# A change to a kernel

A Trainium2 kernel in raw Bass. Each change is traced through the code before it is run; then its result is given, and at the end why.

## The inputs

From the reference program:

~~~python
D_MODEL = 1024
BATCH = 1
SEQ = 512
DEPTH = 2
DEC_BATCH = 8
DEC_SEQ = 4
PAST_LEN = 2048
PAGE_SIZE = 128
N_MIXERS = 2
N_LRU_LAYERS = (DEPTH + 1) // 2
N_SWA_LAYERS = DEPTH // 2
D_RNN = D_MODEL
LRU_BLOCKS = 8
LRU_BLOCK = D_RNN // LRU_BLOCKS
CONV_W = 4
LRU_C = 8.0
N_HEADS = 16
HEAD_DIM = 64
N_KV_HEADS = 2
GROUP = N_HEADS // N_KV_HEADS
WINDOW = 128
BLK = WINDOW
QKV_DIM = (N_HEADS + 2 * N_KV_HEADS) * HEAD_DIM
D_FF = 4 * D_MODEL
ALPHA = (2.0 * DEPTH) ** 0.25
BETA = (8.0 * DEPTH) ** -0.25
LN_EPS = 1e-5
kernel_name = 'hybrid_rglru_swa_sink_decoder_step'
~~~

The reference program's inputs, by name, type and shape:

~~~text
x_prompt: float32 [1, 512, 1024]
x_sample: float32 [8, 4, 1024]
state_lru_h: float32 [1, 8, 1024]
state_lru_conv: float32 [1, 8, 3, 1024]
cache_swa_k: float32 [1, 8, 128, 2, 64]
cache_swa_v: float32 [1, 8, 128, 2, 64]
lru_w_x: float32 [1, 1024, 1024]
lru_b_x: float32 [1, 1024]
lru_w_y: float32 [1, 1024, 1024]
lru_b_y: float32 [1, 1024]
lru_conv_w: float32 [1, 4, 1024]
lru_conv_b: float32 [1, 1024]
lru_w_ga: float32 [1, 8, 128, 128]
lru_b_ga: float32 [1, 8, 128]
lru_w_gi: float32 [1, 8, 128, 128]
lru_b_gi: float32 [1, 8, 128]
lru_lam: float32 [1, 1024]
lru_w_out: float32 [1, 1024, 1024]
lru_b_out: float32 [1, 1024]
swa_w_qkv: float32 [1, 1024, 1280]
swa_b_qkv: float32 [1, 1280]
swa_sinks: float32 [1, 16]
swa_w_o: float32 [1, 1024, 1024]
swa_b_o: float32 [1, 1024]
mlp_w_up: float32 [2, 1024, 4096]
mlp_w_down: float32 [2, 4096, 1024]
ln1_g: float32 [2, 1024]
ln1_b: float32 [2, 1024]
ln2_g: float32 [2, 1024]
ln2_b: float32 [2, 1024]
~~~

## The kernel

This version passes the check below. Parts that the changes do not touch are left out, as marked.

~~~python
import numpy as np
import concourse.bass as bass
from concourse import mybir
from contextlib import ExitStack
F32 = mybir.dt.float32
F32R = mybir.dt.float32r
ALU = mybir.AluOpType
ACT = mybir.ActivationFunctionType
AX = mybir.AxisListType
D = 1024
SEQ, DEC_B, DEC_T = 512, 8, 4
NS = DEC_B * DEC_T
TOK = SEQ + NS
KT = D // 128
DFF = 4 * D
CHUNKS = DFF // 512
# ... lines 17 to 23 left out
HALF = [(0, 256), (256, TOK - 256)]
HW = TOK - 256
BW = TOK // 2
# ... lines 27 to 38 left out
def tile_pos(L, h, m):
    return 16 * L + 8 * h + m
# ... lines 41 to 71 left out
def build(nc, xp_t, xs_t, vec, w_y, w_x, w_ga, w_gi, w_out, w_qkv, w_o, w_up, w_down,
          ck_t, cache_k, cache_v, y_t, small, k_p, v_p, k_s, v_s):
    ctx = ExitStack()
    with ctx:
# ... lines 76 to 88 left out
        x_hi = place("x_hi", [128, KT, TOK], F32R)
        x_lo = place("x_lo", [128, KT, TOK], F32R)
        m_hi = place("m_hi", [128, KT, TOK], F32R)
        m_lo = place("m_lo", [128, KT, TOK], F32R)
        acc = place("acc", [128, KT, TOK], F32)
# ... lines 94 to 96 left out
        xc_hi = place("xc_hi", [128, 2, HW], F32R)
        xc_lo = place("xc_lo", [128, 2, HW], F32R)
        top[0] = t_at["gate_hi"] + 8 * HW * 4 + 4096
        ones = place("ones", [128, 128], F32)
# ... lines 101 to 103 left out
        z = place("z", [128, 2, 2, HW], F32)
        sq = place("sq", [128, 2, HW], F32)
        th_r = place("th_r", [128, 2, HW], F32)
        xc_at = place("xc_even", [128, 2, HW], F32)
        th_g = place("th_g", [128, 2, HW], F32)
        decay = place("decay", [128, 2, HW], F32)
        u = place("u", [128, 2, 3 + 256], F32)
        us = place("us", [128, 2, DEC_B, 3 + DEC_T], F32)
        sums = [[place("sum_a", [128, HW], F32, t_at["z"]), place("sumsq_a", [128, HW], F32, t_at["z"] + 4 * HW)],
                [place("sum_b", [128, HW], F32), place("sumsq_b", [128, HW], F32)]]
        sqt = place("sqt", [128, 2, HW], F32, t_at["sq"])
        red_lo = place("red_lo", [128, 2, HW], F32R)
        red_hi = place("red_hi", [128, 2, HW], F32R, t_at["u"])
        ones_r = place("ones_r", [128, 128], F32R, t_at["gate_hi"] + 12800)
        xc = [xc_at, place("xc_odd", [128, 2, HW], F32, t_at["sum_b"])]
        mean = place("mean", [128, HW], F32, t_at["th_r"])
        rstd = place("rstd", [128, HW], F32, t_at["th_r"] + 4 * HW)
        msq = place("msq", [128, HW], F32, t_at["decay"])
        relu = place("relu", [128, 2, HW], F32, t_at["xc_even"])
        h_sq = place("h_sq", [128, 2, HW], F32, t_at["th_g"])
# ... lines 124 to 132 left out
        m_half = 4 * TOK * 4
# ... lines 134 to 150 left out
        first_raw = place("first_raw", [128, 1024], F32, t_at["gate_hi"] + 8 * HW * 4)
        assert t_at["red_lo"] + 8 * HW == t_at["sum_b"] + 16 * HW
# ... lines 153 to 155 left out
        v_t = place("v_t", [128, TOK], F32, t_at["m_lo"] + m_half)
        k_t = place("k_t", [128, TOK], F32, t_at["m_lo"] + m_half + 4 * TOK)
        v_tok = place("v_tok", [128, NB, 128], F32, t_at["m_lo"] + m_half + 8 * TOK)
        k_tok = place("k_tok", [128, 128], F32, t_at["m_lo"] + m_half + 8 * TOK + 2048)
        kv_new = place("kv_new", [NS, 2, 128], F32, t_at["m_lo"] + m_half + 8 * TOK + 2560)
# ... lines 161 to 163 left out
        sqt_late = place("sqt_late", [128, 2, HW], F32, t_at["z"] + 8 * HW)
# ... lines 165 to 173 left out
        bank = ctx.enter_context(nc.psum_tensor("bank", [128, BANKS, 512], F32))
        def sem(name):
            return ctx.enter_context(nc.semaphore(name))
# ... lines 177 to 193 left out
        s_sqt, s_s1, s_s2 = sem("square_ready"), sem("sum_added"), sem("square_added")
        s_redhi, s_redlo, s_ones = sem("sum_hi_done"), sem("sum_lo_done"), sem("ones_rounded")
        s_var, s_std = sem("variance_ready"), sem("deviation_ready")
        s_xhat, s_y, s_ylo, s_res = sem("normed"), sem("y_ready"), sem("y_lo_done"), sem("residual_done")
        s_yout = [sem("y_out_even"), sem("y_out_odd")]
        s_hhi, s_hsq, s_hlo = sem("hidden_hi"), sem("hidden_sq"), sem("hidden_lo")
        s_xu, s_xd = sem("up_chain_base_arrived"), sem("down_chain_base_arrived")
        s_yin, s_zin = sem("corner_block_arrived"), sem("side_block_arrived")
        s_base, s_first = sem("first_chunk_base_arrived"), sem("first_chunk_added")
        s_ux, s_dx = sem("up_chain_added"), sem("down_chain_added")
        s_uy, s_dy = sem("up_corner_added"), sem("down_corner_added")
        s_up, s_dn = sem("up_product_tile_done"), sem("down_product_pair_done")
        s_keep, s_comb = sem("product_kept"), sem("product_combined")
        s_relu, s_sqd = sem("hidden_rectified"), sem("hidden_squared")
        s_ghi, s_glo, s_gsum = sem("part_hi_done"), sem("part_lo_done"), sem("part_sum_ready")
        s_acc = sem("down_pair_added")
        s_ssum = sem("token_sum_ready")
        s_scaled = sem("residual_scaled")
        s_shi, s_slo = sem("token_sum_hi_done"), sem("token_sum_lo_done")
        s_cache = sem("cache_loaded")
        s_tok = sem("token_major_transposed")
        s_tokc = sem("token_major_copied")
        s_sc, s_sm, s_max = sem("scores_done"), sem("scores_masked"), sem("max_ready")
        s_exp, s_den, s_nrm = sem("exp_done"), sem("denominators_ready"), sem("probs_normed")
        s_pt, s_pt_read = sem("probs_transposed"), sem("probs_t_copied")
# ... lines 219 to 226 stand in the diff
        def turned(l, b):
            return (b + mark[("first", l)] - 4) % BANKS
        def before(l, c):
            return (CHUNKS - 2) * l + c - 1
        def turn_of(l, c):
            return 2 * l + (c > 0)
        def V(name, a=0, n=1):
            at = VEC[name][0]
            return vecs[:, at + a:at + a + n]
        reader = []
        mark = {}
        special = {}
        def plan(name, who, banks=()):
            mark[name] = len(reader)
            for k, b in enumerate(banks):
                special[len(reader) + k] = b
            reader.extend(who)
        def bank_of(n):
            return special[n] if n in special else n % BANKS
        def used_before(n):
            return max(k for k in range(n) if bank_of(k) == bank_of(n))
        for s in range(8):
            plan(("x", s), "AA")
            if s:
                plan(("gate", s - 1), "AAAA")
# ... lines 252 to 260 left out
        def plan_mlp(l):
            plan(("ln", 2 * l, 1), "AV")
            plan(("first", l), "A" * 4 + "V" * 8 + "A" * 4 + "V" * 8)
# ... lines 264 to 266 left out
        def chunk_unit(l, c, at):
            if c == 0:
                return mark[("first", l)] + at
# ... lines 270 to 286 left out
        PV, FILL, SCORE, TRANS = (ab[0], ab[3]), ab[1:3], ab[4:6], ab[6:8]
# ... lines 288 to 296 left out
        mean_bank, column_bank, square_bank, root_bank = (bank_of(unit_of("down", 3, 1, m)) for m in range(4))
# ... lines 298 to 372 left out
        def raw_ready(l, c, k, i=0):
# ... lines 374 to 377 left out
            on, each, base = {U11: (s_xu, 16, 16 * (6 * l + c)), D11: (s_xd, 16, 16 * (7 * l + c + 1)),
# ... lines 379 to 384 left out
            return on, i * each + base
# ... lines 386 to 470 left out
        def mixed(o, dst):
            T = TILES[o]
            src = bank[:, PV[o % 2], 0:256]
            if T < 16:
                n, i = T // 4, 2 * (T % 4)
                return (dst[:, i:i + 2, WIN * n:WIN * n + WIN],
                        src.rearrange("p (i q) -> p i q", i=2))
            return (dst[:, :, SEQ:TOK].rearrange("p i (b t) -> p b i t", t=DEC_T),
                    src.rearrange("p (b i t) -> p b i t", b=DEC_B, i=KT))
# ... lines 480 to 491 left out
        def _(sp):
            def put(st, src):
                n = int(np.prod(src.shape[1:]))
                dst = stage[:, st, 0:n]
                if len(src.shape) == 3:
                    dst = dst.rearrange("p (k c) -> p k c", k=src.shape[1])
                sp.dma_start(dst, src).then_inc(s_arrived[st], 16)
            def load(j, src):
                if emptied[j] is not None:
                    sp.wait_ge(s_wlo, emptied[j] + 1)
                put(where[j][0], src)
# ... lines 503 to 508 left out
            def bring(l, c, k, on, src, after):
                sp.wait_ge(*after)
                sp.dma_start(raw_of(l, c, k), src).then_inc(on, 16)
# ... lines 512 to 553 left out
            def load_x(k):
                sp.dma_start(acc[:, 2 * k:2 * k + 2, 0:256],
# ... lines 556 to 564 left out
            for p in range(4):
                if p == 0:
                    sp.dma_start(acc[:, :, 256:512],
                                 xp_t[:, 256:512].rearrange("(k p) t -> p k t", p=128)).then_inc(s_xb, 16)
                    sp.dma_start(acc[:, :, 512:TOK], xs_t.rearrange("(k p) t -> p k t", p=128)).then_inc(s_xb, 16)
# ... lines 570 to 596 left out
            for k in range(KT):
                sp.wait_ge(s_yout[k % 2], k // 2 + 1)
                sp.dma_start(y_t[128 * k:128 * k + 128, c0:c0 + n], acc[:, k, c0:c0 + n]).then_inc(s_out, 16)
            c0, n = HALF[1]
            for t in range(4):
                sp.wait_ge(s_yout[0], 4 + t + 1)
                sp.wait_ge(*((s_yout[1], 4 + t + 1) if t < 2 else (s_yfin, t - 1)))
                sp.dma_start(y_t[256 * t:256 * t + 256, c0:c0 + n].rearrange("(k p) c -> p k c", p=128),
                             acc[:, 2 * t:2 * t + 2, c0:c0 + n]).then_inc(s_out, 16)
# ... lines 606 to 616 left out
        def _(act):
# ... lines 618 to 623 left out
            def split(js):
                for j in js:
# ... lines 626 to 632 left out
                    A(hi, raw, ACT.Copy).then_inc(s_whi, 1)
            def split_in(l, c, k, i=0):
                act.wait_ge(*raw_ready(l, c, k, i))
                act.wait_ge(*slot_free(l, c, k, i))
                A(w_hi[:, slot_of(l, k), :], raw_of(l, c, k), ACT.Copy).then_inc(s_whi, 1)
            def slab_in(l, k):
# ... lines 639 to 642 left out
                A(w_hi[:, w % SLOTS, :], stage[:, st, :], ACT.Copy).then_inc(s_whi, 1)
# ... lines 644 to 646 left out
            def x_split(h, ks=range(4)):
                c0, n = HALF[h]
                for k in ks:
# ... lines 650 to 653 left out
                    A(x_hi[:, 2 * k:2 * k + 2, c0:c0 + n], acc[:, 2 * k:2 * k + 2, c0:c0 + n], ACT.Copy)\
# ... lines 655 to 693 left out
            def chain_hi(s):
                p, (c0, n) = s // 2, HALF[s % 2]
                act.wait_ge(s_p, s + 1)
                A(m_hi[:, 2 * p:2 * p + 2, c0:c0 + n], z[:, s % 2, :, :n], ACT.Copy).then_inc(s_phi, 1)
            def copy_u(s, t):
                p, h = s // 2, s % 2
                n = HALF[h][1]
                src = unit(mark[("x", s)] + t)
                if h == 1:
                    ordered(A(us[:, t, :, 3:], src[:, 256:n].rearrange("p (b t) -> p b t", t=DEC_T),
                              ACT.Identity, bias=V("b_x", 2 * p + t)))
                A(u[:, t, 3:3 + 256], src[:, 0:256], ACT.Identity, bias=V("b_x", 2 * p + t)).then_inc(s_evA, 1)
# ... lines 706 to 709 left out
            def gelu_in(t):
                A(z[:, 1, t, :], unit(mark[("y", 7)] + t)[:, :HW], ACT.Identity, bias=V("b_y", 6 + t))\
                    .then_inc(s_evA, 1)
            for s in range(8):
# ... lines 714 to 743 left out
                A(xc_hi[:, :, :n], xc[s % 2][:, :, :n], ACT.Copy).then_inc(s_xchi, 1)
# ... lines 745 to 760 left out
            def square(L, h, m):
                c0, n = HALF[h]
                pos = tile_pos(L, h, m)
                act.wait_ge(s_evV, read_by(unit_of("down" if L % 2 else "o", L, h, m) + 1, "V"))
                if pos >= 2:
                    act.wait_ge(s_s2, pos - 1)
                A((sqt_late if L == 2 else sqt)[:, pos % 2, :n], acc[:, m, c0:c0 + n], ACT.Square).then_inc(s_sqt, 1)
# ... lines 768 to 771 left out
            A(z[:, 1, :, :HW], z[:, 1, :, :HW], ACT.Gelu_apprx_tanh).then_inc(s_gelu, 1)
# ... lines 773 to 775 left out
            def norm_stats(L, h):
# ... lines 777 to 779 left out
                if idx:
                    act.wait_ge(s_xhat, 4 * idx)
                A(mean[:, :n], unit(m0)[:, :n], ACT.Copy).then_inc(s_evA, 1)
                act.wait_ge(s_var, idx + 1)
                A(rstd[:, :n], msq[:, :n], ACT.Sqrt).then_inc(s_std, 1)
            def sum_hi(L, h, part):
                _, n = HALF[h]
                no = sum_no(L, h, part)
                act.wait_ge((s_s1, s_s2)[part], tile_pos(L, h, 7) + 1)
# ... lines 789 to 791 left out
                A(red_hi[:, part, :n], sums[h][part][:, :n], ACT.Copy).then_inc(s_redhi, 1)
            def norm_apply(L, h, beside=lambda t: None):
                c0, n = HALF[h]
                idx = 2 * L + h
                for k in range(KT):
                    act.wait_ge(s_xhat, 4 * idx + k // 2 + 1)
                    g, b = V("ln_g", L * KT + k), V("ln_b", L * KT + k)
                    xhat = acc[:, k, c0:c0 + n]
# ... lines 800 to 835 left out
            def token_sum(l, n, hi, raw):
                act.wait_ge(s_ssum, 4 * l + n)
                A(hi, raw, ACT.Copy).then_inc(s_shi, 1)
            def keep(l, c, i, j, t, b, dst, sign=1.0):
                act.wait_ge(*up_done(l, c, j, t, i))
                A(dst, bank[:, turned(l, b + t), 0:dst.shape[1]], ACT.Copy, scale=sign).then_inc(s_keep, 1)
# ... lines 842 to 853 left out
            def part_hi(l, c, i, k):
                act.wait_ge(*summed(l, c, k, i))
                A(parts_of[l][k][0][:, :, :], raw_part(k), ACT.Copy).then_inc(s_ghi, 1)
            def chunk(l, c, i=0):
                first, last = c == 1, c == CHUNKS - 2
# ... lines 859 to 862 left out
                if first:
# ... lines 864 to 866 left out
                if first:
# ... lines 868 to 912 left out
            def scale_residual(l, h):
# ... lines 914 to 918 left out
                for t in range(4):
                    a = acc[:, 2 * t:2 * t + 2, c0:c0 + n]
                    A(a, a, ACT.Copy, scale=ALPHA).then_inc(s_scaled, 1)
# ... lines 922 to 973 left out
            def qkv(g, h, ts=range(4)):
                c0, n = HALF[h]
                for t in ts:
                    i = 4 * g + t
                    src = unit(qkv_unit(g, h, t))[:, :n]
                    if i < 2:
                        A((k_t if i == 0 else v_t)[:, c0:c0 + n], src, ACT.Identity, bias=V("b_qkv", i))\
                            .then_inc(s_evA, 1)
                    else:
                        bq = dv[:, 4, i - 2:i - 1]
                        if h == 1:
                            ordered(A(q_s[:, :, i - 2, :], src[:, 256:n].rearrange("p (b t) -> p b t", t=DEC_T),
                                      ACT.Identity, bias=bq, scale=HD ** -0.5))
                        A(q_tile(i - 2)[:, c0:c0 + 256], src[:, 0:256], ACT.Identity, bias=bq, scale=HD ** -0.5)\
# ... lines 988 to 1003 left out
            def take_transposes(o):
# ... lines 1005 to 1007 left out
                ins = A(probs_t[:, o % 2, 0, :], bank[:, TRANS[0], :], ACT.Copy)
                if step_width(TILES[o]) > WIN:
                    ordered(ins)
                    rows = NS if TILES[o] == 16 else 128
                    ins = A(probs_t[0:rows, o % 2, 1, :], bank[0:rows, TRANS[1], :], ACT.Copy)
                ins.then_inc(s_pt_read, 1)
            def take_mixed(o):
                act.wait_ge(s_pv, o + 1)
                dst, src = mixed(o, x_hi)
                A(dst, src, ACT.Copy).then_inc(s_ohi, 1)
# ... lines 1018 to 1032 left out
            A(v_tok[:, :, :], bank[:, FILL[0], :].rearrange("p (n d) -> p n d", n=NB), ACT.Copy).then_inc(s_tokc, 1)
            act.wait_ge(s_tok, 2)
            A(k_tok[:, :], bank[:, FILL[1], 0:128], ACT.Copy).then_inc(s_tokc, 1)
            A(kv_new[:, :, :], bank[0:NS, FILL[1], 128:384].rearrange("p (n d) -> p n d", n=2), ACT.Copy)\
                .then_inc(s_tokc, 1)
            qkv(2, 0, [1])
            split([oj + 1])
            take_mixed(0)
            for o in range(2, 17):
                take_transposes(o)
                if w_o_slab(o) is not None:
                    split([w_o_slab(o)])
                if o + 2 < 17:
                    exponentials(o + 2)
                if o in (2, 3):
                    qkv(1, 1, [o])
                elif o in (5, 6):
                    qkv(2, 1, [o - 5])
                if o == DEC:
                    act.wait_ge(s_rows, 1)
                    A(rows16[:, :, :, :], bank[:, PV[o % 2], 0:256].rearrange("p (v b d) -> p v b d", v=2, b=2),
                      ACT.Copy).then_inc(s_rowsc, 1)
                for v in mixed_now(o):
                    take_mixed(v)
                if late_now(o) is not None:
# ... lines 1058 to 1063 stand in the diff
            A(fin[:, 4:7], fin[:, 4:7], ACT.Sqrt).then_inc(s_finstd, 1)
            for k in range(0, KT, 2):
                act.wait_ge(s_xhat, 4 * 7 + k // 2 + 1)
                a = acc[:, k, 256:TOK]
                A(a, a, ACT.Identity, bias=V("ln_b", 3 * KT + k), scale=V("ln_g", 3 * KT + k)).then_inc(s_yout[0], 1)
        @block.vector
        def _(dve):
            vt = nc.vector
            seq = [0]
            def ordered(ins):
                seq[0] += 1
                ins.then_inc(s_seqV, 1)
                dve.wait_ge(s_seqV, seq[0])
            def split(js):
                for j in js:
                    hi, lo, raw = split_targets(j)
                    dve.wait_ge(s_whi, j + 1)
                    vt.tensor_tensor(lo, raw, hi.bitcast(F32), ALU.subtract).then_inc(s_wlo, 1)
            def split_in(l, c, k, i=0):
                s = slot_of(l, k)
                dve.wait_ge(s_whi, i * SPLITS + (round_at[(l, c, k)] + 1))
                vt.tensor_tensor(w_lo[:, s, :], raw_of(l, c, k), w_hi[:, s, :].bitcast(F32), ALU.subtract)\
                    .then_inc(s_wlo, 1)
            def slab_in(l, k):
                st, s = up_slab_at[l][k][0], (job_at[("chunk", l, CHUNKS - 1)][1] + k) % SLOTS
                dve.wait_ge(s_whi, round_at[(l, CHUNKS - 1, k)] + 1)
                vt.tensor_tensor(w_lo[:, s, :], stage[:, st, :], w_hi[:, s, :].bitcast(F32), ALU.subtract)\
# ... lines 1091 to 1093 left out
            def token_sums_12(l):
                hi, lo = first_block(0)
                dve.wait_ge(s_y, 8 * (4 * l + 1) + 8)
                vt.tensor_tensor(raw_a[:, :, :], acc[:, 0:4, BW:TOK], acc[:, 4:8, BW:TOK], ALU.subtract).then_inc(s_ssum, 1)
                dve.wait_ge(s_ylo, 8 * (4 * l + 1) + 8)
                dve.wait_ge(s_ssum, 4 * l + 1)
                ordered(vt.tensor_tensor(raw_b[:, :, :], raw_a[:, :, :], hi, ALU.subtract))
                vt.tensor_tensor(raw_b[:, :, :], raw_b[:, :, :], lo, ALU.subtract).then_inc(s_ssum, 1)
            def token_sum_3(l, part):
                hi, lo = first_block(0)
                if part == 0:
                    dve.wait_ge(s_slo, 4 * l + 1)
                    seq[0] += 1
                    vt.tensor_tensor(raw_a[:, :, :], hi, acc[:, 0:4, BW:TOK], ALU.subtract).then_inc(s_seqV, 1)
                else:
                    dve.wait_ge(s_seqV, seq[0])
# ... lines 1110 to 1115 left out
            def token_lo(l, n, lo, hi, raw):
                dve.wait_ge(s_shi, 4 * l + n)
                vt.tensor_tensor(lo, raw, hi.bitcast(F32), ALU.subtract).then_inc(s_slo, 1)
# ... lines 1119 to 1121 left out
            def x_split(h, ks=range(4)):
                c0, n = HALF[h]
                for k in ks:
                    dve.wait_ge(s_xhi, 4 * h + k + 1)
                    vt.tensor_tensor(x_lo[:, 2 * k:2 * k + 2, c0:c0 + n], acc[:, 2 * k:2 * k + 2, c0:c0 + n],
                                     x_hi[:, 2 * k:2 * k + 2, c0:c0 + n].bitcast(F32), ALU.subtract).then_inc(s_xlo, 1)
            vt.memset(ones[:, :], 1.0 / D).then_inc(s_const, 1)
# ... lines 1129 to 1161 left out
            def halo(s):
# ... lines 1163 to 1167 left out
                else:
                    at = VEC["conv_state"][0] + 2 * p * DEC_B * 3
                    state = vecs[:, at:at + 2 * DEC_B * 3].rearrange("p (t b k) -> p t b k", t=2, b=DEC_B)
                    for t in range(2):
                        seq[0] += 1
                        vt.tensor_copy(us[:, t, :, 0:3], state[:, t]).then_inc(s_seqV, 1)
# ... lines 1174 to 1179 left out
            def recur(s):
# ... lines 1181 to 1188 left out
                if h == 1:
                    first = slice(256, n, DEC_T)
                    h0 = V("h0", 2 * p * DEC_B, 2 * DEC_B).rearrange("p (t b) -> p t b", t=2)
                    t3 = tiny[:, 6:8, :]
                    ordered(vt.tensor_tensor(t3, decay[:, :, first], h0, ALU.mult))
                    ordered(vt.tensor_tensor(th_g[:, :, first], th_g[:, :, first], t3, ALU.add))
                    ordered(vt.memset(decay[:, :, first], 0.0))
# ... lines 1196 to 1202 left out
                for t in range(2):
                    m = 2 * p + t
                    seq[0] += 1
                    vt.tensor_copy(out_small[:, m, 0:1], th_r[:, t, 255:256]).then_inc(s_seqV, 1)
                    if h == 1:
                        seq[0] += 1
                        vt.tensor_copy(out_small[:, m, 1:9], th_r[:, t, 256 + DEC_T - 1:n:DEC_T]).then_inc(s_seqV, 1)
# ... lines 1210 to 1214 left out
            def conv_lo(s):
# ... lines 1216 to 1219 left out
                vt.tensor_tensor(xc_lo[:, :, :n], xc[s % 2][:, :, :n], xc_hi[:, :, :n].bitcast(F32), ALU.subtract)\
                    .then_inc(s_xclo, 1)
            def product_lo(s):
                p, (c0, n) = s // 2, HALF[s % 2]
                dve.wait_ge(s_phi, s + 1)
                vt.tensor_tensor(m_lo[:, 2 * p:2 * p + 2, c0:c0 + n], z[:, s % 2, :, :n],
                                 m_hi[:, 2 * p:2 * p + 2, c0:c0 + n].bitcast(F32), ALU.subtract).then_inc(s_plo, 1)
# ... lines 1227 to 1230 left out
            for s in range(8):
# ... lines 1232 to 1241 left out
                for k in range(CONV):
                    for t in range(2):
# ... lines 1244 to 1250 left out
                        if h == 1:
                            seq[0] += 1
                            ins.then_inc(s_seqV, 1)
# ... lines 1254 to 1260 left out
                        else:
                            seq[0] += 1
                            ins.then_inc(s_seqV, 1)
                    if k < CONV - 1:
                        dve.wait_ge(s_seqV, seq[0])
                if h == 1:
                    for t in range(2):
# ... lines 1268 to 1270 left out
                        vt.tensor_copy(rows[:, 0, :], u[:, t, 256:259]).then_inc(s_seqV, 1)
                        vt.tensor_copy(rows[:, 1:9, :], us[:, t, :, DEC_T:DEC_T + 3]).then_inc(s_seqV, 1)
# ... lines 1273 to 1293 left out
            def tile_done(L, h, m, src, n_read):
# ... lines 1295 to 1297 left out
                vt.tensor_tensor(acc[:, m, c0:c0 + n], src[:, :n], acc[:, m, c0:c0 + n], ALU.add)\
                    .then_inc(s_evV, 1)
                pos = tile_pos(L, h, m)
# ... lines 1301 to 1306 left out
                if m == 0:
                    vt.tensor_copy(s1[:, :n], acc[:, m, c0:c0 + n]).then_inc(s_s1, 1)
                else:
                    vt.tensor_tensor(s1[:, :n], acc[:, m, c0:c0 + n], s1[:, :n], ALU.add).then_inc(s_s1, 1)
            def norm_stats(L, h):
# ... lines 1312 to 1315 left out
                ordered(vt.tensor_tensor(msq[:, :n], mean[:, :n], mean[:, :n], ALU.mult))
                vt.tensor_tensor(msq[:, :n], unit(m0 + 1)[:, :n], msq[:, :n], ALU.subtract).then_inc(s_evV, 1)
                dve.wait_ge(s_evV, read_by(m0 + 2, "V"))
                vt.tensor_scalar(msq[:, :n], msq[:, :n], 0.0, EPS, ALU.max, ALU.add).then_inc(s_var, 1)
            def sum_lo(L, h, part):
# ... lines 1321 to 1325 left out
                vt.tensor_tensor(red_lo[:, part, :n], sums[h][part][:, :n], red_hi[:, part, :n].bitcast(F32),
                                 ALU.subtract).then_inc(s_redlo, 1)
            def norm_apply(L, h, after_low=lambda t: None, after_mult=lambda t: None, after_centre=lambda: None,
# ... lines 1329 to 1333 left out
                def wide(a):
                    return a[:, 0:n].rearrange("p (o n) -> p o n", o=1).broadcast_to([128, 2, n])
                def low(t):
# ... lines 1337 to 1339 left out
                    vt.tensor_tensor(pair(x_lo, t), pair(acc, t), pair(x_hi, t).bitcast(F32), ALU.subtract)\
                        .then_inc(s_ylo, 2)
                for t in range(4):
                    seq[0] += 1
                    vt.tensor_tensor(pair(acc, t), pair(acc, t), wide(mean), ALU.subtract).then_inc(s_seqV, 1)
# ... lines 1345 to 1348 left out
                for t in range(4):
                    vt.tensor_tensor(pair(acc, t), pair(acc, t), wide(rstd), ALU.mult).then_inc(s_xhat, 1)
# ... lines 1351 to 1377 left out
            def up(l, q, c=0):
# ... lines 1379 to 1387 left out
                vt.tensor_tensor(m_lo[:, q % 4, c0:c0 + n], h_sq[:, q % 2, :n],
                                 m_hi[:, q % 4, c0:c0 + n].bitcast(F32), ALU.subtract).then_inc(s_hlo, 1)
            def accumulate(l, m):
                c0, n = HALF[1]
                n0 = down_unit(l, 0, 1, m)
                a = acc[:, m, c0:c0 + n]
# ... lines 1394 to 1396 left out
            def accumulate_pair(l, h, m):
# ... lines 1398 to 1400 left out
                a = acc[:, m:m + 2, c0:c0 + n]
# ... lines 1402 to 1409 left out
            def part_lo(l, c, i, k):
# ... lines 1411 to 1414 left out
                vt.tensor_tensor(lo[:, :, :], raw_part(k), hi[:, :, :].bitcast(F32), ALU.subtract).then_inc(s_glo, 1)
            def part_sum(out, a, b, op):
                vt.tensor_tensor(out, a, b, op).then_inc(s_gsum, 1)
            def settle(l, c, i, j, p):
# ... lines 1419 to 1421 left out
                a = acc[:, m:m + 2, c0:c0 + n]
# ... lines 1423 to 1425 left out
                vt.tensor_tensor(a, a, bank[:, b0:b0 + 2, 0:n], ALU.subtract if j in (2, 4) else ALU.add)\
                    .then_inc(s_acc, 1)
            def chunk(l, c, i=0):
                first, last = c == 1, c == CHUNKS - 2
                split_in(l, c, D11, i)
                if first:
# ... lines 1432 to 1434 left out
                if first:
# ... lines 1436 to 1449 left out
                part_sum(h22[:, :, :], h21[:, :, :], h22[:, :, :], ALU.subtract)
# ... lines 1451 to 1453 left out
                part_sum(h21[:, :, :], h11[:, :, :], h21[:, :, :], ALU.subtract)
# ... lines 1455 to 1458 left out
                part_sum(h22[:, :, :], h22[:, :, :], h11[:, :, :], ALU.subtract)
# ... lines 1460 to 1494 left out
            def mlp(l):
# ... lines 1496 to 1540 left out
                vt.tensor_copy(ones_r[:, :], ones[:, :]).then_inc(s_ones, 1)
# ... lines 1542 to 1581 left out
            def mask_max(o):
# ... lines 1583 to 1589 left out
                vt.tensor_copy(probs[:, o % PROBS, :, w:w + 1], sink.rearrange("p (e c) -> p e c", c=1))\
                    .then_inc(s_seqV, 1)
                dve.wait_ge(s_sc, o + 1)
                pr = probs[:, o % PROBS, :, 0:w]
                src = bank[:, SCORE[0]:SCORE[0] + 2, :].rearrange("p v (i c) -> p (v i) c", i=2)[:, :, 0:w]
                if T < 16:
                    mk = V("mask", 2 * WIN - w, w).rearrange("p (o c) -> p o c", o=1).broadcast_to([128, 4, w])
                    vt.tensor_tensor(pr, src, mk, ALU.add).then_inc(s_sm, 1)
                else:
                    mk = V("mask_rows", 0, 2 * w).rearrange("p (b c) -> p b c", b=2)
                    for v in range(2):
                        ins = vt.tensor_tensor(pr[:, 2 * v:2 * v + 2, :], src[:, 2 * v:2 * v + 2, :], mk, ALU.add)
                        if v == 0:
                            seq[0] += 1
                            ins.then_inc(s_seqV, 1)
                    ins.then_inc(s_sm, 1)
                dve.wait_ge(s_sm, o + 1)
                dve.wait_ge(s_seqV, seq[0])
# ... lines 1608 to 1615 left out
            def mixed_lo(o):
                dve.wait_ge(s_ohi, o + 1)
                dst, src = mixed(o, x_lo)
                hi, _ = mixed(o, x_hi)
                vt.tensor_tensor(dst, src, hi.bitcast(F32), ALU.subtract).then_inc(s_olo, 1)
# ... lines 1621 to 1628 left out
            mask_max(4)
            denominators(3)
            mixed_lo(0)
            for o in range(2, 17):
                if o + 3 < 17:
                    mask_max(o + 3)
                if o == DEC - 3:
                    for v in mixed_now(o - 1):
                        mixed_lo(v)
                if late_now(o) is not None:
                    dve.wait_ge(s_res, 16)
                    add_tile("o", 2, 0, late_now(o))
                if o == DEC - 4:
                    continue
                if o + 2 < 17:
                    denominators(o + 2)
                for v in mixed_now(o):
                    mixed_lo(v)
            dve.wait_ge(s_wlo, job_at[("o", 1, 0)][0] + 8)
            tiles("o", 2, (), next_slabs(("mlp", 1)))
            mlp(1)
            def columns(t):
                return acc[:, 2 * t:2 * t + 2, 256:TOK]
            def spread(b):
                return bank[:, b, 0:HW].rearrange("p (o n) -> p o n", o=1).broadcast_to([128, 2, HW])
            def centre(t):
                dve.wait_ge(s_sqt, tile_pos(3, 1, 2 * t + 1) + 1)
                seq[0] += 1
# ... lines 1657 to 1663 stand in the diff
            vt.tensor_scalar(fin[:, 4:7], fin[:, 4:7], 0.0, EPS, ALU.max, ALU.add).then_inc(s_finvar, 1)
            dve.wait_ge(s_finstd, 1)
            ordered(vt.reciprocal(fin[:, 8:11], fin[:, 4:7]))
            vt.tensor_tensor(diag[:, :, :], V("ident", 0, 96)[0:96, :].rearrange("p (o n) -> p o n", o=1)
# ... lines 1668 to 1678 stand in the diff
                dve.wait_ge(s_xhat, 4 * 7 + k // 2 + 1)
                a = acc[:, k, 256:TOK]
                vt.tensor_scalar(a, a, V("ln_g", 3 * KT + k), V("ln_b", 3 * KT + k), ALU.mult, ALU.add)\
                  .then_inc(s_yfin, 1)
        @block.gpsimd
        def _(pool):
            pt = nc.gpsimd
            seq = [0]
            pool.wait_ge(s_vec, 16)
            def residual0(h, ks=range(KT)):
                c0, n = HALF[h]
                for k in ks:
                    pool.wait_ge(s_xlo, 4 * h + k // 2 + 1)
                    pt.tensor_scalar(acc[:, k, c0:c0 + n], acc[:, k, c0:c0 + n], ALPHA, V("b_out", k),
                                     ALU.mult, ALU.add).then_inc(s_res0, 1)
            residual0(0, range(6))
            def low_product(s):
                p, (c0, n) = s // 2, HALF[s % 2]
                pool.wait_ge(s_phi, s + 1)
                pt.tensor_tensor(m_lo[:, 2 * p:2 * p + 2, c0:c0 + n], z[:, s % 2, :, :n],
                                 m_hi[:, 2 * p:2 * p + 2, c0:c0 + n].bitcast(F32), ALU.subtract).then_inc(s_plo, 1)
            pool.wait_ge(s_xchi, 2)
            residual0(0, range(6, 8))
            for s in range(2, 6):
                pool.wait_ge(s_xchi, s + 1)
                residual0(1, range(2 * s - 4, 2 * s - 2))
            def add_square(L, h, m):
                _, n = HALF[h]
                pos = tile_pos(L, h, m)
                s2 = sums[h][1]
                squares = sqt_late if L == 2 else sqt
                pool.wait_ge(s_sqt, pos + 1)
                if pos:
                    pool.wait_ge(s_s2, pos)
                if m == 0:
                    pt.tensor_copy(s2[:, :n], squares[:, pos % 2, :n]).then_inc(s_s2, 1)
                else:
                    pt.tensor_tensor(s2[:, :n], squares[:, pos % 2, :n], s2[:, :n], ALU.add).then_inc(s_s2, 1)
            def residual(L, h):
                c0, n = HALF[h]
                idx = 2 * L + h
                for k in range(KT):
                    a = acc[:, k, c0:c0 + n]
                    if L == 1:
                        pool.wait_ge(s_ylo, 8 * 3 + (k + 1 if h else 2))
                        pt.tensor_scalar(a, a, ALPHA, V("b_o", k), ALU.mult, ALU.add).then_inc(s_res, 1)
                    elif k % 2:
                        pool.wait_ge(s_xhat, 4 * idx + k // 2 + 1)
                        pt.tensor_scalar(a, a, V("ln_g", L * KT + k), V("ln_b", L * KT + k), ALU.mult, ALU.add)\
# ... lines 1728 to 1733 left out
            def added(dst, src, done):
                pt.dma_start(dst, src, accum_op=ALU.add).then_inc(done, 16)
            def up_sum(l, c, k, row, col, on, after):
                pool.wait_ge(*after)
                added(raw_of(l, c, k), up_block(l, c, row, col), on)
            def down_sum(l, c, k, row, col, on, after):
                pool.wait_ge(*after)
                added(raw_of(l, c, k), down_block(l, c, row, col), on)
            def all_sums(l):
                up_sum(l, 1, UT1, 0, 1, s_ux, (s_xu, 16 * (6 * l + 1)))
                up_sum(l, 1, UT2, 0, 1, s_first, (s_base, 16 * (l + 1)))
                up_sum(l, 1, UT2, 1, 1, s_first, (s_first, 48 * l + 16))
                up_sum(l, 1, UT3, 0, 1, s_uy, split_done(l, 1, U22))
                for c in range(1, CHUNKS - 1):
                    up_sum(l, c, UT4, 1, 0, s_first if c == 1 else s_ux, split_done(l, c, UT2))
                    down_sum(l, c, DT1, 0, 1, s_dx, split_done(l, c, D11))
                    down_sum(l, c, DT2, 1, 1, s_dx, split_done(l, c, DT1))
                    down_sum(l, c, DT3, 0, 1, s_dy, split_done(l, c, D22))
                    if c < CHUNKS - 2:
                        up_sum(l, c + 1, UT1, 0, 1, s_ux, split_done(l, c + 1, U11))
                    down_sum(l, c, DT4, 1, 0, s_dx, split_done(l, c, DT2))
                    if c < CHUNKS - 2:
                        up_sum(l, c + 1, UT2, 1, 1, s_ux, split_done(l, c + 1, UT1))
                    if c < CHUNKS - 2:
                        up_sum(l, c + 1, UT3, 0, 1, s_uy, split_done(l, c + 1, U22))
            def mlp(l):
                L = 2 * l + 1
                if l:
                    all_sums(l)
                for m in range(KT):
                    add_square(L, 0, m)
                if l:
                    residual(L, 0)
# ... lines 1767 to 1772 stand in the diff
                        pt.tensor_scalar(a, a, V("ln_g", 3 * KT + k), V("ln_b", 3 * KT + k), ALU.mult, ALU.add)\
                          .then_inc(s_yout[1], 1)
                    return
                residual(L, 0)
                residual(L, 1)
            tiles(0)
            all_sums(0)
            pool.wait_ge(s_wlo, slabs_of(0, CHUNKS - 1) + 8)
            pool.wait_ge(*up_done(0, CHUNKS - 2, 6, 1))
            pool.dma_start(kc_t[:, :, :], ck_t).then_inc(s_cache, 16)
            pool.dma_start(vc[:, :, :], cache_v.rearrange("b s c -> s b c")).then_inc(s_cache, 16)
            pool.dma_start(k_s[:, 0:WIN - DEC_T, :], cache_k[:, DEC_T:WIN, :]).then_inc(s_kept, 16)
            pool.dma_start(v_s[:, 0:WIN - DEC_T, :], cache_v[:, DEC_T:WIN, :]).then_inc(s_kept, 16)
            pool.dma_start(small, out_small[:, :, :]).then_inc(s_kept, 16)
            mlp(0)
            def normalise(o):
                w = step_width(TILES[o])
                pool.wait_ge(s_den, o + 1)
                for e in range(4):
                    pr = probs[:, o % PROBS, e, 0:w]
                    pt.tensor_scalar(pr, pr, stat[:, o % 4, 6, e:e + 1], 1.0, ALU.mult, ALU.mult).then_inc(s_nrm, 1)
            def slab_lo(j):
                hi, lo, raw = split_targets(j)
                pool.wait_ge(s_whi, j + 1)
                pool.wait_ge(s_wlo, j)
                pt.tensor_tensor(lo, raw, hi.bitcast(F32), ALU.subtract).then_inc(s_wlo, 1)
# ... lines 1799 to 1816 left out
        def _(pe):
# ... lines 1818 to 1859 left out
            def norm_sums(L, h):
# ... lines 1861 to 1871 left out
                pe.wait_ge(s_s1, tile_pos(L, h, 7) + 1)
                free_bank(n0)
                mm(bank[:, n0 % BANKS, :n], ones[:, :], sums[h][0][:, :n], start=True, stop=True).then_inc(s_unit, 1)
                pe.wait_ge(s_s2, tile_pos(L, h, 7) + 1)
                free_bank(n0 + 1)
                mm(bank[:, (n0 + 1) % BANKS, :n], ones[:, :], sums[h][1][:, :n], start=True, stop=True)\
                    .then_inc(s_unit, 1)
            def group_by_k(ns, h, pieces_of, ready, middle=None):
# ... lines 1880 to 1882 left out
                for k in range(KT):
                    for on in ready(k):
                        pe.wait_ge(*on)
# ... lines 1886 to 1895 left out
            def group_by_half(n0, h, pieces_of, ready, middle=None, early=3, tile=3, own_bank=free_bank):
# ... lines 1897 to 1907 left out
                for k in range(4):
                    for on in ready(k):
                        pe.wait_ge(*on)
# ... lines 1911 to 1914 left out
                for t in range(4):
                    for k in range(4, KT):
                        if t == 0:
                            for on in ready(k):
                                pe.wait_ge(*on)
# ... lines 1920 to 1923 left out
            for _ in range(WARM):
                mm(bank[:, BANKS - 1, 0:128], ones[:, :], ones[:, :], start=True, stop=True)
# ... lines 1926 to 1986 left out
            def project(l):
                L = 2 * l
                src = (m_hi, m_lo) if l == 0 else (x_hi, x_lo)
                for h in range(l, 2):
                    for m in range(KT):
                        j, w0 = job_at[("o", l, m // 4)]
                        if l == 0 and h == 0:
                            n0 = unit_of("o", L, 0, m)
                            if m == 0:
                                first_tiles(n0, j, lambda t: quad_pieces(w0, t, 0, *src))
                            if m == 4:
                                group_by_half(n0, 0, lambda t: quad_pieces(w0, t, 0, *src),
# ... lines 1999 to 2002 left out
                        if l == 0 and m < 2 and h == 1:
                            if m == 0:
                                two_tiles(unit_of("o", L, 1, 0), lambda t: quad_pieces(w0, t, 1, *src))
# ... lines 2006 to 2012 left out
                        pieces = quad_pieces(w0, m % 4, h, *src)
# ... lines 2014 to 2039 left out
            def up_product(l, c, i, k_w, xs, b, fresh=False, free=lambda t: None):
# ... lines 2041 to 2043 left out
                for t in range(2):
# ... lines 2045 to 2047 left out
                    for k in range(4):
                        at = 256 * k + 128 * t
                        wh, wl = w_hi[:, s, at:at + 128], w_lo[:, s, at:at + 128]
                        mm(out, wh, xh[:, k, :], start=(fresh and k == 0), stop=False, skip_group_check=True)
                        mm(out, wh, xl[:, k, :], start=False, stop=False, skip_group_check=True)
                        ins = mm(out, wl, xh[:, k, :], start=False, stop=(k == 3), skip_group_check=True)
                    ins.then_inc(s_up, 1)
            def down_product(l, c, i, k_w, part, b, fresh=False, free=lambda p: ()):
# ... lines 2056 to 2059 left out
                for m in range(4):
                    if m % 2 == 0:
                        for on in free(m // 2):
                            pe.wait_ge(*on)
                    out = bank[:, turned(l, b + m), 0:xh.shape[2]]
                    for k in range(2):
                        at = 512 * k + 128 * m
                        wh, wl = w_hi[:, s, at:at + 128], w_lo[:, s, at:at + 128]
                        mm(out, wh, xh[:, k, :], start=(fresh and k == 0), stop=False, skip_group_check=True)
                        mm(out, wh, xl[:, k, :], start=False, stop=False, skip_group_check=True)
                        ins = mm(out, wl, xh[:, k, :], start=False, stop=(k == 1), skip_group_check=True)
                    if m % 2:
                        ins.then_inc(s_dn, 1)
            def chunk(l, c, i=0):
                a11, a12 = ((x_hi[:, k:k + 4, 0:BW], x_lo[:, k:k + 4, 0:BW]) for k in (0, 4))
                a22 = (x_hi[:, 4:8, BW:TOK], x_lo[:, 4:8, BW:TOK])
                def read(b):
                    if c == 1:
                        m = (turned(l, b) - mark[("first", l)]) % BANKS
# ... lines 2079 to 2107 left out
            def loop_bank(l, n):
                prev = n - BANKS
                if 0 <= n - mark[("last", l)] < BANKS:
                    b = (n - mark[("first", l)] + 4) % BANKS
# ... lines 2112 to 2138 left out
            def scores(o):
# ... lines 2140 to 2154 left out
                else:
                    pe.wait_ge(s_cache, 32)
                    for v in range(2):
                        for bq in range(2):
                            for j in range(4):
# ... lines 2160 to 2163 left out
                                ins = mm(out[:, WIN:WIN + NS], qs, k_t[HD * v:HD * v + HD, SEQ:TOK],
# ... lines 2165 to 2248 left out
                ins = nc.tensor.transpose(bank[:, FILL[0], 128 * n:128 * n + 128], v_t[:, 128 * n:128 * n + 128], ident)
            ins.then_inc(s_tok, 1)
            nc.tensor.transpose(bank[:, FILL[1], 0:128], k_t[:, SEQ - 128:SEQ], ident)
            nc.tensor.transpose(bank[0:NS, FILL[1], 128:256], k_t[:, SEQ:TOK], ident)
            nc.tensor.transpose(bank[0:NS, FILL[1], 256:384], v_t[:, SEQ:TOK], ident).then_inc(s_tok, 1)
            qkv(2, 0, 1)
            values(0)
            for o in range(2, 17):
                if o + 3 < 17:
                    scores(o + 3)
                transposes(o)
                if o == DEC + 1:
                    decode_columns()
                if o in (2, 3):
                    pe.wait_ge(s_tokc, 1 if o == 2 else 3)
                    qkv(1, 1, o)
                elif o in (5, 6):
                    qkv(2, 1, o - 5)
                elif late_now(o) is not None:
                    late_tile(late_now(o))
                if o == DEC:
                    decode_rows()
                for v in mixed_now(o):
                    if v != DEC:
                        values(v)
# ... lines 2274 to 2295 stand in the diff
                ins = mm(bank[:, root_bank, 96 * b:96 * b + 96], ones[0:96, :], diag[:, b, :], start=True, stop=True)
            ins.then_inc(s_finroot, 1)
def kernel(x_prompt, x_sample, state_lru_h, state_lru_conv, cache_swa_k, cache_swa_v,
           lru_w_x, lru_b_x, lru_w_y, lru_b_y, lru_conv_w, lru_conv_b,
           lru_w_ga, lru_b_ga, lru_w_gi, lru_b_gi, lru_lam, lru_w_out, lru_b_out,
           swa_w_qkv, swa_b_qkv, swa_sinks, swa_w_o, swa_b_o,
           mlp_w_up, mlp_w_down, ln1_g, ln1_b, ln2_g, ln2_b):
    import concourse.bacc as bacc
    from concourse.bass_utils import run_bass_kernel_spmd
    (x_prompt, x_sample, state_lru_h, state_lru_conv, cache_swa_k, cache_swa_v, lru_w_x, lru_b_x, lru_w_y, lru_b_y,
     lru_conv_w, lru_conv_b, lru_w_ga, lru_b_ga, lru_w_gi, lru_b_gi, lru_lam, lru_w_out, lru_b_out, swa_w_qkv,
     swa_b_qkv, swa_sinks, swa_w_o, swa_b_o, mlp_w_up, mlp_w_down, ln1_g, ln1_b, ln2_g, ln2_b) = map(np.asarray, (
         x_prompt, x_sample, state_lru_h, state_lru_conv, cache_swa_k, cache_swa_v, lru_w_x, lru_b_x, lru_w_y,
         lru_b_y, lru_conv_w, lru_conv_b, lru_w_ga, lru_b_ga, lru_w_gi, lru_b_gi, lru_lam, lru_w_out, lru_b_out,
         swa_w_qkv, swa_b_qkv, swa_sinks, swa_w_o, swa_b_o, mlp_w_up, mlp_w_down, ln1_g, ln1_b, ln2_g, ln2_b))
    nq = NKV * GRP * HD
    q_cols = np.arange(nq).reshape(NKV, GRP, HD).transpose(1, 0, 2).reshape(-1)
    cols = np.concatenate([np.arange(nq, nq + 2 * NKV * HD), q_cols])
    def tiles(a):
        a = a.reshape(-1, a.shape[-1] // 128, 128)
        return a.transpose(2, 0, 1).reshape(128, -1)
    def tiles_first(a):
        return a.reshape(-1, KT, 128).transpose(2, 1, 0).reshape(128, -1)
    row, col = np.arange(WIN)[:, None], np.arange(2 * WIN)[None, :]
# ... lines 2320 to 2328 left out
    parts = {
# ... lines 2330 to 2336 left out
        "sinks": np.broadcast_to(sinks.reshape(NKV, GRP // 2, 2).transpose(1, 0, 2).reshape(1, 16), (128, 16)),
# ... lines 2338 to 2360 left out
    outs = {"y_t": (D, TOK), "small": (128, KT, 36), "k_p": (WIN, kv), "v_p": (WIN, kv),
# ... lines 2362 to 2377 left out
~~~

## The check

Each version is built for the chip and then run in the instruction-level simulator with its race detector on. The run must end, and the outputs must be finite and agree with the reference within bounds. A version can fail by a data race, a semaphore race, a deadlock, NaN or inf, wrong values, a read of memory that it has not written, or a refusal by the build. The simulator fills memory that was never written with NaN and refuses most reads of bytes that still belong to an earlier tile.

## Change 1, to the kernel above

~~~diff
--- before.py
+++ after.py
@@ -219,8 +219,9 @@
         s_pv, s_ohi, s_olo = sem("values_done"), sem("mixed_hi"), sem("mixed_lo")
         s_rows, s_rowsc = sem("decode_rows_done"), sem("decode_rows_copied")
         s_fin, s_finsq, s_finvar = sem("final_sums_done"), sem("final_mean_squared"), sem("final_variance_ready")
+        s_finmean = sem("final_mean_copied")
         s_finstd, s_diag, s_finroot = sem("final_deviation_ready"), sem("diagonal_ready"), sem("final_root_spread")
-        s_yfin = sem("y_out_vector")
+        s_yfin, s_centred = sem("y_out_vector"), sem("last_pair_centred")
         s_out, s_kept, s_kv_kept = sem("trunk_written"), sem("states_written"), sem("new_keys_values_written")
         s_seqA, s_seqV, s_seqP = sem("scalar_order"), sem("vector_order"), sem("pool_order")
         block = ctx.enter_context(nc.Block())
@@ -1058,6 +1059,9 @@
                     square(2, 0, late_now(o))
             tiles(2, (), next_slabs(("mlp", 1)))
             mlp(1)
+            act.wait_ge(s_fin, 1)
+            act.wait_ge(s_xhat, 4 * 7)
+            A(mean[:, :], bank[:, mean_bank, 0:HW], ACT.Copy).then_inc(s_finmean, 1)
             act.wait_ge(s_fin, 2)
             A(fin[:, 0:3], bank[0:96, column_bank, 0:3], ACT.Square).then_inc(s_finsq, 1)
             act.wait_ge(s_finvar, 1)
@@ -1657,7 +1661,6 @@
                 vt.tensor_tensor(columns(t), columns(t), spread(mean_bank), ALU.subtract).then_inc(s_seqV, 1)
             dve.wait_ge(s_fin, 1)
             centre(0)
-            centre(1)
             dve.wait_ge(s_fin, 3)
             dve.wait_ge(s_finsq, 1)
             ordered(vt.tensor_tensor(fin[:, 4:7], bank[0:96, square_bank, 0:3], fin[:, 0:3], ALU.subtract))
@@ -1668,11 +1671,13 @@
                              .broadcast_to([96, 3, 96]),
                              fin[:, 8:11].rearrange("p (b o) -> p b o", o=1).broadcast_to([96, 3, 96]), ALU.mult)\
                 .then_inc(s_diag, 1)
+            centre(1)
             centre(2)
-            centre(3)
             dve.wait_ge(s_seqV, seq[0])
             dve.wait_ge(s_finroot, 1)
             for t in range(4):
+                if t == 3:
+                    dve.wait_ge(s_centred, 1)
                 vt.scalar_tensor_tensor(columns(t), columns(t), float(D), spread(root_bank), ALU.mult, ALU.mult)\
                     .then_inc(s_xhat, 1)
             for k in (5, 7):
@@ -1767,6 +1772,11 @@
                 for m in range(KT - l):
                     add_square(L, 1, m)
                 if l:
+                    pool.wait_ge(s_finmean, 1)
+                    pool.wait_ge(s_sqt, tile_pos(3, 1, 7) + 1)
+                    a = acc[:, 6:8, 256:TOK]
+                    pt.tensor_tensor(a, a, mean[:, :].rearrange("p (o n) -> p o n", o=1).broadcast_to([128, 2, HW]),
+                                     ALU.subtract).then_inc(s_centred, 1)
                     for k in (1, 3):
                         pool.wait_ge(s_xhat, 4 * 7 + k // 2 + 1)
                         a = acc[:, k, 256:TOK]
@@ -2274,22 +2284,25 @@
             project(1)
             mlp(1)
             mean_of, squares_of = sums[1]
+            last = tile_pos(3, 1, 7)
+            def column(b, on, src, first):
+                return mm(bank[0:96, on, b:b + 1], src[:, 96 * b:96 * b + 96], ones[:, 0:1], start=first, stop=not first,
+                          skip_group_check=True)
             pe.wait_ge(s_s1, tile_pos(3, 1, 6) + 1)
             mm(bank[:, mean_bank, 0:HW], ones[:, :], mean_of[:, :], start=True, stop=False)
+            for b in range(3):
+                column(b, column_bank, mean_of, True)
+            pe.wait_ge(s_s2, last)
+            for b in range(3):
+                column(b, square_bank, squares_of, True)
             pe.wait_ge(s_evV, read_by(unit_of("down", 3, 1, 7) + 1, "V"))
             mm(bank[:, mean_bank, 0:HW], ones[:, :], acc[:, KT - 1, 256:TOK], start=False, stop=True).then_inc(s_fin, 1)
             for b in range(3):
-                out = bank[0:96, column_bank, b:b + 1]
-                mm(out, mean_of[:, 96 * b:96 * b + 96], ones[:, 0:1], start=True, stop=False)
-                ins = mm(out, acc[:, KT - 1, 256 + 96 * b:352 + 96 * b], ones[:, 0:1], start=False, stop=True)
+                ins = column(b, column_bank, acc[:, KT - 1, 256:TOK], False)
             ins.then_inc(s_fin, 1)
-            last = tile_pos(3, 1, 7)
-            pe.wait_ge(s_s2, last)
             pe.wait_ge(s_sqt, last + 1)
             for b in range(3):
-                out = bank[0:96, square_bank, b:b + 1]
-                mm(out, squares_of[:, 96 * b:96 * b + 96], ones[:, 0:1], start=True, stop=False)
-                ins = mm(out, sqt[:, last % 2, 96 * b:96 * b + 96], ones[:, 0:1], start=False, stop=True)
+                ins = column(b, square_bank, sqt[:, last % 2, :], False)
             ins.then_inc(s_fin, 1)
             pe.wait_ge(s_diag, 1)
             for b in range(3):
~~~

### Trace

1. The hunks in order.
   - Semaphores `s_finmean` and `s_centred` are added.
   - ScalarE gains waits on `s_fin` 1 and `s_xhat` 28, then a copy of `mean_bank` into SBUF `mean`, incrementing `s_finmean`.
   - VectorE drops `centre(1)` from its early place and `centre(3)` altogether; `centre(1)` moves after `diag`.
   - The multiply loop waits on `s_centred` 1 at t=3.
   - GpSimd subtracts `mean` from `acc[:, 6:8, 256:TOK]`, incrementing `s_centred`.
   - TensorE issues the three `column_bank` and three `square_bank` opening matmuls early, and the closing ones later, with `skip_group_check=True`.

2. Numbers. TOK = 512+32 = 544, so HW = 288 and `256:TOK` has 288 columns, three blocks of 96. `tile_pos(3,1,7)` = 48+8+7 = 63. So `last` = 63, and the full square count is `s_sqt` 64.

3. The ScalarE copy. `mean[:, :]` is [128,288] fp32, and the source `bank[:, mean_bank, 0:HW]` has the same shape. ScalarE may read PSUM. Could an earlier reader of `mean` still be running? `norm_apply` of index 6 subtracts `wide(mean)` and then makes the multiplies that increment `s_xhat`. The printed wait `act.wait_ge(s_xhat, 4 * 7)` requires all 28 of them. That closes the old reads of `mean`. Placements on lines 165 to 173 are left out, so an overlay there cannot be judged.

4. Is the source ready? TensorE increments `s_fin` on the closing matmul into `mean_bank`, `... acc[:, KT - 1, 256:TOK], start=False, stop=True).then_inc(s_fin, 1)`. The ScalarE wait on 1 covers it. VectorE also waits `s_fin` 1 and then runs `centre(0)`, which reads `spread(mean_bank)`. Two engines may therefore read that bank at once. The Trainium skill's PSUM page counts read against read in one bank and quadrant as a collision. Nothing orders the ScalarE copy against `centre(0)`. This is a hazard on the chip; whether the simulator reports reads against reads is not settled by the code.

5. The GpSimd subtract. Its operands are `acc` and `mean`, both in SBUF, so the ban on PSUM for that engine is respected; the broadcast gives [128,2,288]. Its waits are `pool.wait_ge(s_finmean, 1)` and `pool.wait_ge(s_sqt, tile_pos(3, 1, 7) + 1)`, that is 64. It writes `acc[:, 6:8, 256:TOK]` in place. Which readers of raw tiles 6 and 7 must be finished? Among them:
   - The ScalarE squares: 64 increments of `s_sqt` cover them.
   - The mean matmul on tile 7: `s_fin` 1, through `s_finmean`, covers it.
   - The column matmuls on tile 7: `ins = column(b, column_bank, acc[:, KT - 1, 256:TOK], False)` for b = 0, 1, 2, reading columns 256:352, 352:448 and 448:544 of tile 7. These come after the `s_fin` 1 increment in program order, and their completion is first announced by `ins.then_inc(s_fin, 1)`, value 2.

6. Does anything make GpSimd wait for `s_fin` 2? ScalarE runs: wait `s_fin` 1, wait `s_xhat` 28, copy with `s_finmean`, and only then `act.wait_ge(s_fin, 2)`. So `s_finmean` can be 1 while `s_fin` is still 1. The `s_sqt` 64 increment comes from a ScalarE square gated by `s_evV` and `s_s2`, neither of which depends on the column matmuls. GpSimd's preceding work is `add_square(L, 1, m)` for m = 0..6, ending at tile 6's square, which also says nothing of these matmuls. TensorE has no wait on GpSimd between `s_fin` 1 and 2 either.

7. The write of `acc[:, 7, 256:544]` by GpSimd and the three TensorE reads of those bytes are therefore unordered. The two are on different queues, and the only chain between them starts one matmul too early. In the version before, tile 7 was centred by `centre(3)` on VectorE after `dve.wait_ge(s_fin, 3)`, which followed `s_fin` 2. That ordering left with the removed call. The short column matmuls may well finish first in time, but no semaphore states it. This is a data race.

8. The other moved subtractions. `centre(0)` writes tiles 0 and 1, which the closing matmuls do not read; its own wait is `s_sqt` at tile 1's value. `centre(1)` and `centre(2)` now follow `s_fin` 3. `dve.wait_ge(s_seqV, seq[0])` before the multiply loop covers all three, and t=3 waits on `s_centred`. `mean_of` and `squares_of` are separate buffers already held by `s_s1` and `s_s2`. These close.

9. The TensorE groups. The early loop issues `column(b, column_bank, mean_of, True)` for b = 0, 1, 2, all in one bank on partitions 0:96.
   - b=0 with start clears the bank's bits over three quadrants and sets column 0.
   - b=1 with start clears again, dropping column 0's bit, and sets column 1.
   - b=2 leaves only column 2's bit set.

   The Trainium skill's PSUM page gives this zero region: the whole 2 KiB bank times the quadrants written. The later `start=False` matmuls then overwrite columns 0 and 1 and add only on column 2. The old code closed each group before opening the next, so it was safe.

10. Consequence of step 9. For tokens in the first two blocks, `fin[:, 0:3]` squares tile 7's share alone, and `square_bank` holds only tile 7's squares, about one eighth of the total. The variance comes out several times too small and the normalised values too large, still finite because of `ALU.max` with 0 and `EPS`. `skip_group_check=True` keeps a group check from objecting. So there would be wrong values as well, compared only at the end.

11. Deadlock check. `s_finmean` needs `s_fin` 1 and `s_xhat` 28, both earlier. `s_centred` needs `s_finmean` and `s_sqt` 64. The VectorE multiply at t=3 needs `s_centred`. GpSimd's later waits on `s_xhat` for k=1 and 3 need t=0 and t=1, which precede the t=3 wait. There is no cycle.

12. Weighing. Two strong faults stand: the unordered GpSimd write of tile 7 against TensorE's column reads (steps 6 and 7), and the cleared written-bits (step 9). The missing order holds on every schedule, and a race detector meets it during the run, before outputs are compared. The bank read by two engines (step 4) points the same way. The forecast is a data race, with wrong values as the next candidate.

Verdict before the run: it fails with a data race (chance of passing: 3 in 100).

### Result

The version failed with a data race.

~~~text
PsumBankConflict: PSUM bank conflict (core 0): DVE READ(bank) and the earlier Activation READ(bank) both use PSUM bank 2, partitions 0-31, and nothing orders them: the earlier instruction is Activation instruction #1060 and engine DVE is only synchronized with Activation instructions through #1058.
Prior Instruction I-2550 : ACT Activation wait:S[normed]>=28 out=[dt.float32@mean_83_set:[[288, 128], [1, 288]]] in=[dt.float32@bank_set+1024:[[4096, 128], [1, 288]], 0, 1, 0] func=ActivationFunctionType.Copy  update:S[final_mean_copied]++1
Current Instruction I-4939 : DVE TensorTensor wait:S[square_ready]>=58 out=[dt.float32@acc_56_set+256:[[4352, 128], [544, 2], [1, 288]]] in=[dt.float32@acc_56_set+256:[[4352, 128], [544, 2], [1, 288]], dt.float32@bank_set+1024:[[4096, 128], [0, 2], [1, 288]]] op=AluOpType.subtract  update:S[vector_order]++1
~~~

## Trying a fix

Step 4 found it: Activation I-2550 is the `mean` copy, DVE I-4939 is `centre(0)` (`square_ready` 58), both on PSUM bank 2. `centre(0)` must follow `s_finmean`. Steps 6 and 7 need GpSimd to await `s_fin` 2; step 9 needs one start per bank.

~~~diff
--- before.py
+++ after.py
@@ -1661,4 +1661,5 @@
                 vt.tensor_tensor(columns(t), columns(t), spread(mean_bank), ALU.subtract).then_inc(s_seqV, 1)
             dve.wait_ge(s_fin, 1)
+            dve.wait_ge(s_finmean, 1)
             centre(0)
             dve.wait_ge(s_fin, 3)
@@ -1774,4 +1775,5 @@
                 if l:
                     pool.wait_ge(s_finmean, 1)
+                    pool.wait_ge(s_fin, 2)
                     pool.wait_ge(s_sqt, tile_pos(3, 1, 7) + 1)
                     a = acc[:, 6:8, 256:TOK]
@@ -2287,5 +2289,5 @@
             last = tile_pos(3, 1, 7)
             def column(b, on, src, first):
-                return mm(bank[0:96, on, b:b + 1], src[:, 96 * b:96 * b + 96], ones[:, 0:1], start=first, stop=not first,
+                return mm(bank[0:96, on, b:b + 1], src[:, 96 * b:96 * b + 96], ones[:, 0:1], start=(first and b == 0), stop=not first,
                           skip_group_check=True)
             pe.wait_ge(s_s1, tile_pos(3, 1, 6) + 1)
~~~

All VectorE reads of `mean_bank` now follow the ScalarE copy, and the write to tile 7 follows TensorE's column reads. In each column bank only b=0 clears the bits, so columns 1 and 2 overwrite and all three later add. The new waits close no cycle, since the copy and `s_fin` 2 need neither `centre(0)` nor GpSimd's subtraction. Remaining risks are left-out placements around `mean` and the handling of groups opened without a start. Chance of passing: 86 in 100.

The patched version passed the check.

The run confirms that the three edits together pass; no run tested either later hunk alone, and the patched version was not run on a chip. The patch cures the fault. It gives up the overlap of `centre(0)` with the copy, and it holds back tile 6's subtraction too, though the column matmuls read only tile 7. The kept `dve.wait_ge(s_fin, 1)` adds nothing: `s_finmean` follows it. No other printed line needs mending.

## Why change 1 failed

The rule that decides the case is in the Trainium skill's PSUM page: two engines may not access one bank and quadrant together, two reads included. Before the change, the printed lines show no ScalarE read of `mean_bank`, so `centre(0)` had no such partner.

The chip is exposed too: that page measured ScalarE-read against VectorE-read raising `PSUM_COLLISION`, with wrong data, when they overlap. That this pair overlaps in time is likely, but was not run.

The trace in hindsight. The forecast of a data race was right, but steps 6, 7 and 12 rested it mainly on GpSimd writing tile 7 against the column matmuls, and the run reported another pair. Step 4 named that pair and left open whether the simulator objects to reads against reads; it does.

Step 7, "starts one matmul too early": three column matmuls remain after `s_fin` 1. Step 8, "These close": not for `centre(0)`, whose read of `mean_bank` is half of the fault.

The tile 7 race and the cleared written-bits of step 9 follow from the code, but no run showed either. The patched version has neither: it adds `pool.wait_ge(s_fin, 2)` and `start=(first and b == 0)`. Step 3 left the placements of lines 165 to 173 open; the passing run reported nothing there.

To carry over. When a change adds an engine's read or write of a PSUM bank that another engine also reads or writes in the same 32-partition quadrant, find the wait that orders the two accesses. For two reads, a shared wait on the producing matmul does not.
